# A change to a kernel

A Trainium2 kernel in Tile. Each change is traced through the code before it is run; then its result is given, and at the end why.

## The inputs

From the reference program:

~~~python
D_MODEL = 1024
BATCH = 1
SEQ = 256
DEPTH = 1
DEC_BATCH = 1
DEC_SEQ = 2048
PAST_LEN = 512
GRID_W = 64
MIX_W = D_MODEL
GROUP_W = MIX_W // 4
N_IN_BLOCKS = 10
D_FF = 4 * D_MODEL
EPS = 1e-6
F_MIN = 1e-30
ADA_CHUNKS = 6
CONV_K = 31
CONV_PAD = CONV_K // 2
GM_CHUNK = 128
GM_HEADS = 4
GM_HD = GROUP_W // GM_HEADS
HG_HEADS = 4
HG_DK = GROUP_W // HG_HEADS
HG_CHUNK = 64
S5_IN = 16
S5_GROUPS = GROUP_W // S5_IN
S5_P = 64
POS_BASE = 10000.0
kernel_name = 'hybrid_diffusion_ctx_prefix_step'
_first_inputs = setup_inputs
_narrow_inputs = setup_inputs
~~~

The reference program's inputs, by name, type and shape:

~~~text
x_prompt: float32 [1, 256, 1024]
x_sample: float32 [1, 2048, 1024]
state_hgrn: float32 [1, 1, 2, 4, 64, 64]
state_s5_re: float32 [1, 1, 2, 16, 64]
state_s5_im: float32 [1, 1, 2, 16, 64]
c: float32 [1, 1024]
c_ctx: float32 [1024]
norm1_g: float32 [1, 1024]
norm2_g: float32 [1, 1024]
ada_w: float32 [1, 1024, 6144]
ada_b: float32 [1, 6144]
w_in: float32 [1, 1024, 2560]
conv_w: float32 [1, 31, 256]
conv_b: float32 [1, 256]
conv_ln_g: float32 [1, 256]
conv_ln_b: float32 [1, 256]
gmlp_norm_g: float32 [1, 256]
gmlp_ws: float32 [1, 4, 128, 128]
gmlp_bs: float32 [1, 4, 128]
hgrn_lb_logits: float32 [2, 1, 256]
hgrn_norm_g: float32 [1, 256]
s5_a_re: float32 [1, 2, 16, 64]
s5_a_im: float32 [1, 2, 16, 64]
s5_log_dt: float32 [1, 2, 16]
s5_b_re: float32 [1, 2, 16, 64, 16]
s5_b_im: float32 [1, 2, 16, 64, 16]
s5_c_re: float32 [1, 2, 16, 16, 64]
s5_c_im: float32 [1, 2, 16, 16, 64]
s5_d: float32 [1, 256]
s5_glu_w: float32 [1, 256, 256]
s5_glu_b: float32 [1, 256]
w_out: float32 [1, 1024, 1024]
mlp_w1: float32 [1, 1024, 4096]
mlp_w2: float32 [1, 4096, 1024]
final_norm_g: float32 [1024]
~~~

## The kernel

This version passes the check below. Parts that the changes do not touch are left out, as marked.

~~~python
import math
from contextlib import ExitStack
import numpy as np
import concourse.bass as bass
import concourse.tile as tile
from concourse import mybir
from concourse._compat import with_exitstack
F32 = mybir.dt.float32
F32R = mybir.dt.float32r
I32 = mybir.dt.int32
AF = mybir.ActivationFunctionType
ALU = mybir.AluOpType
AX = mybir.AxisListType
PSUM = bass.MemoryType.PSUM
DRAM = bass.MemoryType.DRAM
D_MODEL = 1024
GW = 256
GRID_W = 64
EPS = 1e-6
F_MIN = 1e-30
CONV_K = 31
PAD = 15
HEADS = 4
DK = 64
S5G = 16
S5L = 8
CTX = 256
LAT = 2048
TOK = CTX + LAT
JC = CTX // S5L
JL = LAT // S5L
J = JC + JL
CH = 128
NCH = TOK // CH
TWO_PI = 2.0 * math.pi
BLOCKS = [(0, 256, 0)] + [(256 + 512 * i, 512, 1) for i in range(4)]
DEFER = (1, 3)
AHEAD = 2
X0 = 3132
ROT = ((0, 1, 2, 3), (0, 1))
P1_ORDER = [1, 2, 3, 4, 0]
class Carve:
    def __init__(self, tile_):
        self.t, self.end, self.tags, self.n = tile_, 0, {}, {}
    def tile(self, shape, dt, tag, name, bufs=1):
        size = int(np.prod(shape[1:]))
        if tag not in self.tags:
            self.tags[tag] = (self.end, size)
            self.end += size * bufs
        at, most = self.tags[tag]
        i = self.n[tag] = (self.n.get(tag, -1) + 1) % bufs
        assert size <= most and self.end <= self.t.shape[1]
        v = self.t[:, at + i * most:at + i * most + size]
        if len(shape) > 2:
            v = v.rearrange("p (a b) -> p a b", a=shape[1])
        return v
@with_exitstack
def trunk_kernel(ctx, tc, I, O):
    nc = tc.nc
    V, A, G, PE, SP = nc.vector, nc.scalar, nc.gpsimd, nc.tensor, nc.sync
    dram = ctx.enter_context(tc.tile_pool(name="dram", bufs=1, space=DRAM))
    cst = ctx.enter_context(tc.tile_pool(name="cst", bufs=1))
    wts = ctx.enter_context(tc.tile_pool(name="wts", bufs=1))
    act = ctx.enter_context(tc.tile_pool(name="act", bufs=1))
    psums = {}
    uid = [0]
    def nm(s):
        uid[0] += 1
        return f"{s}_{uid[0]}"
    def pg():
        return psums["g"].tile([128, 512], F32, tag="pg", name=nm("pg"))
    def pa():
        return psums["a"].tile([128, 512], F32, tag="pa", name=nm("pa"))
    def pb():
        return psums["b"].tile([128, 512], F32, tag="pb", name=nm("pb"))
    def pdd():
        return psums["d"].tile([128, 512], F32, tag="pd", name=nm("pd"))
    def psc():
        return psums["s"].tile([128, 1024], F32, tag="ps", name=nm("psc"))
    def f32(ap):
        return ap.bitcast(F32)
    def const(name, shape, src, dt=F32, pool=None, q=None):
        t = (pool or cst).tile(shape, dt, tag=name, name=name)
        (q or SP).dma_start(t, src)
        return t
    s5p = cst.tile([128, 3, 16], F32, tag="s5p", name="s5p")
# ... lines 87 to 92 left out
    ident = const("ident", [128, 128], I["ident"], q=A)
    ones = cst.tile([128, 128], F32, tag="ones", name="ones")
    V.memset(ones, 1.0)
    hones = cst.tile([128, 128], F32, tag="hones", name="hones")
# ... lines 97 to 99 left out
    hind = cst.tile([128, 2], F32, tag="hind", name="hind")
    V.tensor_copy(hind, hones[:, 0:128:64])
    epsb = cst.tile([128, 1], F32, tag="epsb", name="epsb")
    V.memset(epsb, EPS)
    lb = cst.tile([128, 4], F32, tag="lb", name="lb")
    omlb = cst.tile([128, 4], F32, tag="omlb", name="omlb")
    lbt = cst.tile([128, 4], F32, tag="lbt", name="lbt")
    def lower_bounds():
        V.tensor_tensor(lb, lbl, lbl, ALU.subtract)
        A.activation(lb, lb, AF.Exp)
        V.reciprocal(lbt, lb)
        V.tensor_tensor(lb, lb, lbt, ALU.mult)
        V.tensor_tensor(lb, lb, lb, ALU.subtract)
        V.tensor_scalar(omlb, lb, -1.0, 1.0, ALU.mult, ALU.add)
    nlo = [0]
    def wtile():
        return wts.tile([128, 2, 1024], F32R, tag="whl", name=nm("whl"), bufs=4)
    def split_unit(raw, pool_only, w=1024, every=3, t=None):
        t = t or wtile()
        hi, lo = t[:, 0, :], t[:, 1, :]
        A.activation(hi[:, :w], raw[:, :w], AF.Copy)
        nlo[0] += 1
        if pool_only or nlo[0] % every == 0:
            for h_ in (slice(0, 512), slice(512, w)):
                G.tensor_tensor(lo[:, h_], raw[:, h_], f32(hi[:, h_]), ALU.subtract)
        else:
            V.tensor_tensor(lo[:, :w], raw[:, :w], f32(hi[:, :w]), ALU.subtract)
        return hi, lo
    def load_unit(src, pool_only=True, every=3):
        raw = wts.tile([128, 1024], F32, tag="wraw", name=nm("wraw"), bufs=3)
        SP.dma_start(raw, src)
        return split_unit(raw, pool_only, every=every)
    kept = {}
    def kept_unit(name, i, pool_only=True, every=3, keep=True):
        t = wtile()
        if (name, i) in kept:
            SP.dma_start(f32(t), f32(kept[name, i]))
            return t[:, 0, :], t[:, 1, :]
        raw = wts.tile([128, 1024], F32, tag="wraw", name=nm("wraw"), bufs=3)
        SP.dma_start(raw, I[name][i])
        split_unit(raw, pool_only, every=every, t=t)
        kept[name, i] = dt_(f"{name}_hl{i}", [128, 2, 1024], F32R)
        SP.dma_start(f32(kept[name, i]), f32(t))
        return t[:, 0, :], t[:, 1, :]
    def gemm_cm(ps, n, unit, hs, ts=None):
        ts = ts or slice(0, n)
        hi, lo = unit
        for k in range(8):
            wh, wl = hi[:, k * 128:(k + 1) * 128], lo[:, k * 128:(k + 1) * 128]
            xh, xl = hs[k]
            PE.matmul(ps[:, :n], wh, xh[:, ts], start=k == 0, stop=False)
            PE.matmul(ps[:, :n], wh, xl[:, ts], start=False, stop=False)
            PE.matmul(ps[:, :n], wl, xh[:, ts], start=False, stop=k == 7)
    csil = cst.tile([128, 8, 2], F32, tag="csil", name="csil")
    A.activation(csil, cond, AF.Sigmoid)
    V.tensor_tensor(csil, csil, cond, ALU.mult)
    adaT = cst.tile([128, 48, 2], F32, tag="adaT", name="adaT")
    gs1 = cst.tile([128, 2, 8], F32, tag="gs1", name="gs1")
    gs2 = cst.tile([128, 2, 8], F32, tag="gs2", name="gs2")
    def dt_(name, shape, dt=F32):
        return dram.tile(shape, dt, tag=name, name=name)
    NB = len(BLOCKS)
    hD = [dt_(f"hD{b}", [2, 128, 8, BLOCKS[b][1]], F32R) for b in range(NB)]
    mixD = [dt_(f"mixD{b}", [128, 8, BLOCKS[b][1]]) for b in range(NB)]
    qD = [dt_(f"qD{b}", [128, 4, BLOCKS[b][1]]) for b in range(NB)]
# ... lines 165 to 172 left out
    def xblock(pool, b, bufs=1, w=None, halves=1, engs=None, pos=False):
        t0, n, _ = BLOCKS[b]
        x8 = pool.tile([128, 8, w or n], F32, tag="x8", name=nm("x8"), bufs=bufs)
# ... lines 176 to 192 left out
    def rms_rstd(pool, x8, n, eng=None, ps=None, cols=False):
        acc = None
        for k in range(8):
            sq = pool.tile([128, x8.shape[2]], F32, tag="sq", name=nm("sq"), bufs=2)
# ... lines 197 to 201 left out
        ps = ps or pa()
# ... lines 203 to 206 left out
    def rstd_sums(sq, n, ps, heads=1):
        ind = hind if heads > 1 else ones[:, 0:1]
        for i in range(n // 128):
            PE.matmul(ps[:, i * heads:(i + 1) * heads], sq[:, i * 128:(i + 1) * 128], ind, start=True, stop=True)
    def rstd_rows(n, scale, ps, heads=1, in_place=False, sums=None):
        m = n // 128
        r = act.tile([128, 8], F32, tag="rcol", name=nm("rcol"), bufs=2)[:, :m * heads]
# ... lines 214 to 222 left out
        rstd = act.tile([128, 512], F32, tag="rstd", name=nm("rstd"), bufs=2)
        A.activation(rstd[:, :n], ps[:, :n], AF.Copy)
        return rstd
    def rstd_cols(sq, n, scale, ps, heads=1, in_place=False):
        rstd_sums(sq, n, ps, heads=heads)
        return rstd_rows(n, scale, ps, heads, in_place)
    def rstd_of(ps, n, scale, in_place=False):
        A.activation(ps[:, :n], ps[:, :n], AF.Sqrt, bias=epsb, scale=scale)
        rstd = ps if in_place else act.tile([128, 512], F32, tag="rstd", name=nm("rstd"), bufs=2)
        V.reciprocal(rstd[:, :n], ps[:, :n])
        return rstd
    def hl(pool, w=512):
        hi = pool.tile([128, w], F32R, tag="hi", name=nm("hi"))
        lo = pool.tile([128, w], F32R, tag="lo", name=nm("lo"))
        return hi, lo
    def modulate1(pool, hpool, x8, n, rstd, gain, shift, k, w=512, t=None):
        if t is None:
            t = pool.tile([128, w], F32, tag="hm", name=nm("hm"), bufs=2)
        V.scalar_tensor_tensor(t[:, :n], x8[:, k, :n], gain[:, k:k + 1], rstd[:, :n], ALU.mult, ALU.mult)
        hi, lo = hl(hpool, w)
        A.activation(hi[:, :n], t[:, :n], AF.Identity, bias=shift[:, k:k + 1])
        V.scalar_tensor_tensor(lo[:, :n], t[:, :n], shift[:, k:k + 1], f32(hi[:, :n]), ALU.add, ALU.subtract)
        return hi, lo
    def modulate(pool, hpool, x8, n, rstd, gain, shift, w=512, hms=None):
        return [modulate1(pool, hpool, x8, n, rstd, gain, shift, k, w, hms and hms[k % 2]) for k in range(8)]
    rt8 = cst.tile([128, 16], F32, tag="rt8", name="rt8")
    def s5_pack(pk):
        cut = lambda o, k: pk[:, 16 * o:16 * o + 16 * k]
        pw = {q: (cut(2 + i, 1), cut(3 + i, 1)) for i, q in ((0, 1), (2, 2), (4, 4))}
        pb = [cut(8 + 16 * i, 16).rearrange("p (g n) -> p g n", g=16) for i in range(2)]
        pc = [cut(40 + 16 * i, 16).rearrange("p (g n) -> p g n", g=16) for i in range(2)]
        return cut(0, 1), cut(1, 1), pw, pb, pc
    def cmul(eng, o, a, b, tmp):
        eng.tensor_tensor(o[0], a[0], b[0], ALU.mult)
        eng.tensor_tensor(tmp, a[1], b[1], ALU.mult)
        eng.tensor_tensor(o[0], o[0], tmp, ALU.subtract)
        eng.tensor_tensor(o[1], a[0], b[1], ALU.mult)
        eng.tensor_tensor(tmp, a[1], b[0], ALU.mult)
        eng.tensor_tensor(o[1], o[1], tmp, ALU.add)
    def s5_small(sp):
        def sm(tag, shape=(128, 16)):
            return sp.tile(list(shape), F32, tag=tag, name=nm(tag))
# ... lines 265 to 267 left out
        def tt(o, a, b, op):
            V.tensor_tensor(o, a, b, op)
# ... lines 270 to 288 left out
        MAGIC = 12582912.0
# ... lines 290 to 292 left out
        def reduce_angle(r, th, kk):
            V.tensor_scalar(kk, th, 1.0 / TWO_PI, MAGIC, ALU.mult, ALU.add)
            V.tensor_scalar(kk, kk, MAGIC, None, ALU.subtract)
            V.scalar_tensor_tensor(r, kk, -C1, th, ALU.mult, ALU.add)
            V.scalar_tensor_tensor(r, kk, -C2, r, ALU.mult, ALU.add)
            V.scalar_tensor_tensor(r, kk, -C3, r, ALU.mult, ALU.add)
            V.tensor_scalar(r, r, 3.1415925, -3.1415925, ALU.min, ALU.max)
        def sincos(si, co, cm1, r):
            A.activation(si, r, AF.Sin)
            A.activation(cm1, r, AF.Sin, scale=0.5)
            V.scalar_tensor_tensor(cm1, cm1, -2.0, cm1, ALU.mult, ALU.mult)
            V.tensor_scalar(co, cm1, 1.0, None, ALU.add)
# ... lines 305 to 330 left out
        def csq(o, a):
            tt(o[0], a[0], a[0], ALU.mult)
            tt(t1, a[1], a[1], ALU.mult)
            tt(o[0], o[0], t1, ALU.subtract)
            V.scalar_tensor_tensor(o[1], a[0], 2.0, a[1], ALU.mult, ALU.mult)
# ... lines 336 to 342 left out
        for t_, off, one in ((pb, 0, (u8r.unsqueeze(2), u8i.unsqueeze(2))),
                             (pc, 1, (pb[0][:, :, 15:16], pb[1][:, :, 15:16]))):
# ... lines 345 to 355 left out
    def s5_tables(sp, scr, small):
        def sm(tag, shape=(128, 16)):
            return sp.tile(list(shape), F32, tag=tag, name=nm(tag))
# ... lines 359 to 383 left out
        def cm(o, a, br, bi, g_, n):
            t = [sm(x, (128, 512))[:, :2 * g_ * n].rearrange("p (r g n) -> p r g n", r=2, n=n) for x in ("tA", "tB")]
            for t_, b_ in zip(t, (br, bi)):
                V.tensor_tensor(t_, a, b_.unsqueeze(1).unsqueeze(3).to_broadcast([128, 2, g_, n]), ALU.mult)
            V.tensor_tensor(o[:, 0], t[0][:, 0], t[1][:, 1], ALU.subtract)
            V.tensor_tensor(o[:, 1], t[0][:, 1], t[1][:, 0], ALU.add)
        for q in range(4):
# ... lines 391 to 403 left out
            for ri in range(2):
# ... lines 405 to 407 left out
                ps = psums["t" if q < 2 else "u"].tile([128, 512], F32, tag="pt", name=nm("pt"))
# ... lines 409 to 426 left out
            ps = psums["t" if q < 2 else "u"].tile([128, 512], F32, tag="pt", name=nm("pt"))
# ... lines 428 to 438 left out
    def s5_kernels():
        for s in range(8):
            SP.dma_start(tabD[:, 16 * s:16 * s + 16, 0:128].rearrange("g c f -> c g f"),
                         kdD[:, :, 7 - s:15 - s, :].rearrange("c g d o -> c g (d o)"))
    def ada_late(ap_):
        c32 = cond32(ap_)
        for q in range(16):
            aws = []
            for r in range(2):
                aw = ap_.tile([128, 4, 256], F32, tag="awt", name=nm("awt"), bufs=2)
# ... lines 449 to 455 left out
    tot = cst.tile([128, 4, NCH], F32, tag="tot", name="tot")
    def pass1_save(b, hs):
        n = BLOCKS[b][1]
        if b != P1_ORDER[-1]:
            for k in range(8):
                SP.dma_start(f32(hD[b][0, :, k, :]), f32(hs[k][0][:, :n]))
                SP.dma_start(f32(hD[b][1, :, k, :]), f32(hs[k][1][:, :n]))
    def pass1_h(b, xp, hp, pre):
        t0, n, c = BLOCKS[b]
        x8, rstd = pre
        hs = modulate(xp, hp, x8, n, rstd, gs1[:, c, :], adaT[:, 0:8, c])
        pass1_save(b, hs)
        return hs
    def pass1_x(b, xp):
        x8 = xblock(xp, b, w=512, halves=4)
        return x8, rms_rstd(xp, x8, BLOCKS[b][1], V)
    def gemm_tm(ps, w, xs, wh, wl, first, last):
        xh, xl = xs
        PE.matmul(ps[:, :w], xh, wh, start=first, stop=False)
        PE.matmul(ps[:, :w], xl, wh, start=False, stop=False)
        PE.matmul(ps[:, :w], xh, wl, start=False, stop=last)
    def t_out(b, i, ps, vt, p1):
        A.activation(vt[:, i, :], ps[:, 0:256], AF.Copy)
        st = p1.tile([128, 256], F32, tag="st", name=nm("st"), bufs=2)
        A.activation(st, ps[:, 256:512], AF.Copy)
        r0 = BLOCKS[b][0] + i * 128
        dst = s5uD[0][r0:r0 + 128, :] if b == 0 else s5uD[1][r0 - CTX:r0 - CTX + 128, :]
        SP.dma_start(dst, st)
    def vt_tile(p1):
        return p1.tile([128, 4, 256], F32, tag="vt", name=nm("vt"), bufs=2)
    def q_out(b, ps, p1):
        n = BLOCKS[b][1]
        qn = p1.tile([128, 512], F32, tag="qn", name=nm("qn"))
        A.activation(qn[:, :n], ps[:, :n], AF.Sigmoid)
        V.tensor_tensor(qn[:, :n], ps[:, :n], qn[:, :n], ALU.mult)
        return qn
    def f_tile(p1):
        return p1.tile([128, 1024], F32, tag="f", name=nm("f"), bufs=2)
    def f_out(b, h, ps, f):
        n = BLOCKS[b][1]
        v = f[:, (h % 2) * n:(h % 2 + 1) * n]
        A.activation(v, ps[:, :n], AF.Sigmoid)
        A.activation(v, v, AF.Identity, bias=lb[:, h:h + 1], scale=omlb[:, h:h + 1])
    def pass1_t(b, hs, p1):
        us = [kept_unit("w_p1t", i) for i in range(4)]
        vt = vt_tile(p1)
        for i in range(BLOCKS[b][1] // CH):
            ps = pg()
            for k in range(8):
                wh, wl = (x[:, (k % 2) * 512:(k % 2) * 512 + 512] for x in us[k // 2])
                gemm_tm(ps, 512, [x[:, i * 128:(i + 1) * 128] for x in hs[k]], wh, wl, k == 0, k == 7)
            t_out(b, i, ps, vt, p1)
        return vt
    def pass1_g(b, pair, hs, p1):
        n = BLOCKS[b][1]
        ps = pg()
        gemm_cm(ps, n, kept_unit("w_p1c", 3 * pair), hs)
        qn = q_out(b, ps, p1)
        f = f_tile(p1)
        for hh in range(2):
            ps = pg()
            gemm_cm(ps, n, kept_unit("w_p1c", 3 * pair + 1 + hh), hs)
            f_out(b, 2 * pair + hh, ps, f)
        return qn, f
    def cond32(rpool):
        c32 = rpool.tile([128, 8, 32], F32, tag="c32", name=nm("c32"))
        G.memset(c32, 0.0)
        G.tensor_copy(c32[:, :, 0:2], csil)
        return c32
    def ada_unit(pt, aws, c32, rpool, blocks):
        for r in range(2):
            for j in range(4):
                PE.matmul(pt[32 * j:32 * j + 32, 0:256], c32[:, 4 * r + j, :], aws[r][:, j, :],
                          start=r == 0, stop=r == 1)
        row = rpool.tile([128, 256], F32, tag="row", name=nm("row"))
        A.activation(row, pt[:, 0:256], AF.Copy)
        for j in range(2):
            PE.matmul(pt[:, 256 + 2 * j:258 + 2 * j], row[:, j * 128:(j + 1) * 128], sel, start=True, stop=True)
        V.tensor_tensor(adaT[:, blocks, :], pt[:, 256:260].rearrange("p (j c) -> p j c", j=2),
                        adab[:, blocks].unsqueeze(2).to_broadcast([128, 2, 2]), ALU.add)
    def first_block(b, adap, xp, hp, p1):
# ... lines 537 to 539 left out
        def load(k):
            aw = adap.tile([128, 8, 256], F32, tag="aw", name=nm("aw"), bufs=2)
            SP.dma_start(aw, I["ada_w0"][k])
            raw = wts.tile([128, 1024], F32, tag="wraw", name=nm("wraw"), bufs=3)
            SP.dma_start(raw[:, 0:512], I["w_p1t"][k // 2][:, (k % 2) * 512:(k % 2) * 512 + 512])
            SP.dma_start(raw[:, 512:w].rearrange("p (u f) -> p u f", u=2),
                         I["w_p1c"][0:2, :, k * 128:(k + 1) * 128].rearrange("u p f -> p u f"))
            return aw, raw
# ... lines 548 to 551 left out
        ps = pg()
        for k in range(0, 8, 2):
            sq = [xp.tile([128, 512], F32, tag=tag, name=nm("sq"), bufs=2) for tag in ("sq", "hm")]
# ... lines 555 to 561 left out
        hs, ws_ = [], []
        def ready(k):
            aw, raw = loads[k]
            ada_unit(pa(), (aw[:, 0:4], aw[:, 4:8]), c32, adap, slice(k, k + 9, 8))
            V.scalar_tensor_tensor(gs1[:, :, k], adaT[:, 8 + k, :], 1.0, n1g[:, k:k + 1].to_broadcast([128, 2]),
                                   ALU.add, ALU.mult)
            hs.append(modulate1(xp, hp, x8, n, rstd, gs1[:, c, :], adaT[:, 0:8, c], k))
            ws_.append(split_unit(raw, True, w))
        ready(0)
        for k in range(8):
# ... lines 572 to 574 left out
            if k == 0:
                pts = [psums["w"].tile([128, 512], F32, tag="pw", name=nm("pw")) for _ in range(m - 1)] + [pg()]
# ... lines 577 to 580 left out
            for i in range(2):
                ws = slice(512 + 128 * i, 640 + 128 * i)
                PE.matmul(pcs[i][:, :n], hi[:, ws], hs[k][0][:, :n], start=k == 0, stop=False)
                PE.matmul(pcs[i][:, :n], hi[:, ws], hs[k][1][:, :n], start=False, stop=False)
                PE.matmul(pcs[i][:, :n], lo[:, ws], hs[k][0][:, :n], start=False, stop=k == 7)
            if k + 4 < 8:
                loads.append(load(k + 4))
        state0.append((b, pts, pcs, hs, p1))
    state0 = []
    def first_out():
        b, pts, pcs, hs, p1 = state0[0]
        m, n = len(pts), BLOCKS[b][1]
        pass1_save(b, hs)
        vt = vt_tile(p1)
        qn = q_out(b, pcs[0], p1)
        f = f_tile(p1)
        f_out(b, 0, pcs[1], f)
        for i in (m - 1,) + tuple(range(m - 1)):
            t_out(b, i, pts[i], vt, p1)
        ps = pg()
        gemm_cm(ps, n, kept_unit("w_p1c", 2), hs)
        f_out(b, 1, ps, f)
        first.extend((hs, vt, (qn, f)))
    first = []
    def hgrn_local(b, pair, qn, f, vt, p1, qz, Sx, masks_):
        t0, n, c = BLOCKS[b]
        n2 = 2 * n
        m = n // CH
        m2 = 2 * m
        c0 = t0 // CH
        def w(tag):
            return p1.tile([128, 1024], F32, tag=tag, name=nm(tag), bufs=2)
        kt, q, at = w("kt"), w("q"), w("at")
        f = f[:, :n2]
        for hh in range(2):
            for d in range(2):
                SP.dma_start(q[64 * d:64 * d + 64, hh * n:(hh + 1) * n], qn[hh * 64:hh * 64 + 64, :n])
        G.tensor_scalar(kt[:, :n2], f, -1.0, 1.0, ALU.mult, ALU.add)
        V.tensor_scalar(f, f, F_MIN, None, ALU.max)
        sc = psc()
        for i in range(m2):
            s_ = slice(i * 128, i * 128 + 128)
            PE.matmul(sc[:, s_], kt[:, s_], q[:, s_], start=True, stop=True)
        V.tensor_tensor(q[:, :n2], q[:, :n2], f, ALU.mult)
        A.activation(at[:, :n2], sc[:, :n2], AF.Copy)
        yield
        tcur = f
        tnx = p1.tile([128, 768], F32, tag="tnx", name=nm("tnx"), bufs=2)
        a3 = at[:, :n2].rearrange("p (m t) -> p m t", t=128)
        for lv in range(7):
            cs = 1 << lv
            mm = n2 // (2 * cs)
            def v4(t, lo_, hi_, half):
                return t[lo_:hi_, :n2].rearrange("p (m two c) -> p m two c", two=2, c=cs)[:, :, half, :]
            tv = tcur.rearrange("p (m two) -> p m two", two=2)
            def tb(lo_, hi_, half):
                return tv[lo_:hi_, :, half:half + 1].to_broadcast([64, mm, cs])
            if lv < len(qz):
                z = qz[lv]
            else:
                z = p1.tile([128, 1024], F32, tag="qzr", name=nm("qzr"), bufs=2)
                G.memset(v4(z, 0, 64, 0), 0.0)
                G.memset(v4(z, 64, 128, 1), 0.0)
            A.activation(v4(z, 0, 64, 1), v4(q, 0, 64, 1), AF.Copy)
            A.activation(v4(z, 64, 128, 0), v4(q, 64, 128, 0), AF.Copy)
            sc = psc()
            hm = mm // 2
            for hh in range(2):
                for i in range(hh * m, hh * m + m):
                    s_ = slice(i * 128, i * 128 + 128)
                    PE.matmul(sc[:, s_], kt[:, s_], z[:, s_], start=True, stop=True)
                hs_ = slice(hh * hm, hh * hm + hm)
                for eng, lo_, hi_, half in ((V, 0, 64, 0), (G, 64, 128, 1)):
                    kv = v4(kt, lo_, hi_, half)[:, hs_, :]
                    eng.tensor_tensor(kv, kv, tb(lo_, hi_, 1 - half)[:, hs_, :], ALU.mult)
            V.tensor_tensor(v4(q, 0, 64, 1), v4(q, 0, 64, 1), tb(0, 64, 0), ALU.mult)
            V.tensor_tensor(v4(q, 64, 128, 0), v4(q, 64, 128, 0), tb(64, 128, 1), ALU.mult)
            if lv == 6:
                V.tensor_tensor(tot[:, 2 * pair:2 * pair + 2, c0:c0 + m],
                                tv[:, :, 0].rearrange("p (h m) -> p h m", h=2),
                                tv[:, :, 1].rearrange("p (h m) -> p h m", h=2), ALU.mult)
            else:
                nxt = tnx[:, 512 * (lv % 2):512 * (lv % 2) + mm]
                V.tensor_tensor(nxt, tv[:, :, 0], tv[:, :, 1], ALU.mult)
                tcur = nxt
            s3 = sc[:, :n2].rearrange("p (m t) -> p m t", t=128)
            if lv >= 5:
                for o_ in range(0, 128, cs):
                    x_ = o_ ^ cs
                    A.activation(a3[o_:o_ + cs, :, x_:x_ + cs], s3[o_:o_ + cs, :, x_:x_ + cs], AF.Copy)
            else:
                V.copy_predicated(a3, masks_[:, lv, :].unsqueeze(1).to_broadcast([128, m2, 128]), s3)
            yield
        SP.dma_start(qD[b][:, 2 * pair:2 * pair + 2, :], q[:, :n2].rearrange("p (h t) -> p h t", h=2))
        pt = psc()
        for i in range(m2):
            PE.transpose(pt[:, i * 128:i * 128 + 128], kt[:, i * 128:i * 128 + 128], ident)
        A.activation(kt[:, :n2], pt[:, :n2], AF.Copy)
        po = psc()
        for i in range(m):
            for hh in range(2):
                h = 2 * pair + hh
                PE.matmul(po[hh * 64:hh * 64 + 64, i * 128:i * 128 + 128], vt[:, i, h * 64:h * 64 + 64],
                          at[:, hh * n + i * 128:hh * n + i * 128 + 128], start=True, stop=True)
        ol = at
        A.activation(ol[:, :n], po[:, :n], AF.Copy)
        SP.dma_start(oD[b][:, pair, :], ol[:, :n])
        for hh in range(2):
            h = 2 * pair + hh
            for i in range(m):
                o_ = 512 + (hh * m + i) * 64
                PE.matmul(po[:, o_:o_ + 64], kt[:, hh * n + i * 128:hh * n + i * 128 + 128],
                          vt[:, i, h * 64:h * 64 + 64], start=True, stop=True)
        pd = po[:, 512:512 + m2 * 64].rearrange("p (h m v) -> p h m v", h=2, v=64)
        St, i0 = (Sx[0], 0) if b == 0 else (Sx[1], c0 - CTX // CH)
        A.activation(St[0:64, 2 * pair:2 * pair + 2, i0 + 2:i0 + 2 + m, :], pd[0:64], AF.Copy)
        A.activation(St[64:128, 2 * pair:2 * pair + 2, i0:i0 + m, :], pd[64:128], AF.Copy)
        yield
    def hgrn_states(Sx):
        for seg, (St, k) in enumerate(zip(Sx, (CTX // CH, LAT // CH))):
            base = 0 if seg == 0 else CTX // CH
# ... lines 702 to 719 left out
    def s5_io(sp):
        s0 = sp.tile([128, 2, 16], F32, tag="s0", name="s0")
        SP.dma_start(s0[:, 0, :], I["state_s5_re"])
        SP.dma_start(s0[:, 1, :], I["state_s5_im"])
        return s0
    def s5_ctx(sp, phc, rtc):
        def w(tag):
            return sp.tile([128, 16, JC], F32, tag=tag, name=nm(tag))
        u = w("u")
        pu = pdd()
        for q in range(4):
            zc = sp.tile([JC, 8, 64], F32, tag="zc", name=nm("zc"), bufs=2)
            SP.dma_start(zc, s5uD[0][:, 64 * q:64 * q + 64].rearrange("(j s) c -> j s c", s=8))
            uc = sp.tile([JC, 4, 128], F32, tag="uc", name=nm("uc"))
# ... lines 734 to 740 left out
        for q in range(4):
            ta = sp.tile([128, 4, 256], F32, tag="ta", name=nm("ta"), bufs=2)
# ... lines 743 to 753 left out
        yield
        def rot(eng, a):
            m = [w(f"m{i}") for i in range(4)]
            for o, x, y_ in ((m[0], a[0], phc[0]), (m[1], a[1], phc[1]), (m[2], a[1], phc[0]), (m[3], a[0], phc[1])):
                eng.tensor_tensor(o, x, y_, ALU.mult)
            return m
# ... lines 760 to 768 left out
        hh = [w("dr"), w("di")]
        so = sp.tile([128, 2, 16], F32, tag="so", name="so")
# ... lines 771 to 781 left out
        py = pdd()
        for q in range(4):
            tb = sp.tile([128, 4, 384], F32, tag="tb", name=nm("tb"), bufs=2)
# ... lines 785 to 790 left out
        for qh in range(2):
            yc = sp.tile([128, 4, 256], F32, tag="ta", name=nm("yc"), bufs=2)
# ... lines 793 to 800 left out
    def s5_lat(sp, s0):
        pk = sp.tile([128, 72 * 16], F32, tag="pk", name="pk2")
        SP.dma_start(pk, smD)
        _, _, _, pb, pc = s5_pack(pk)
        for q in range(4):
            cs = slice(64 * q, 64 * q + 64)
            zl = sp.tile([128, 2, 8, 64], F32, tag="zl", name=nm("zl"))
            for a in range(2):
                SP.dma_start(zl[:, a], s5uD[1][1024 * a:1024 * a + 1024, cs].rearrange("(j s) c -> j s c", s=8))
            ul = sp.tile([128, 2, 4, 128], F32, tag="ul", name=nm("ul"))
# ... lines 811 to 813 left out
            yl = sp.tile([128, 2, 8, 64], F32, tag="yl", name=nm("yl"))
            for gq in range(4):
                g = 4 * q + gq
                def w(tag, bufs=2):
                    return sp.tile([128, JL], F32, tag=tag, name=nm(tag), bufs=bufs)
                tab = sp.tile([128, 640], F32, tag="tab", name=nm("tab"), bufs=2)
                SP.dma_start(tab, tabD[g])
                ph = sp.tile([128, 2, JL], F32, tag="ph", name=nm("ph"), bufs=2)
                v = [ph[:, ri, :].rearrange("p (a b) -> p a b", a=16) for ri in range(2)]
                cmul(G, v, [x[:, g, :].unsqueeze(1).to_broadcast([128, 16, 16]) for x in pb],
                     [x[:, g, :].unsqueeze(2).to_broadcast([128, 16, 16]) for x in pc],
                     sp.tile([128, 16, 16], F32, tag="tC", name=nm("tC")))
# ... lines 826 to 834 left out
                d2 = sp.tile([128, 2, JL], F32, tag="d", name=nm("d"), bufs=2)
# ... lines 836 to 839 left out
                def rot(a, dve):
                    m = [w(f"m{i}", 1 if i < 3 else 2) for i in range(4)]
                    for i, (x, y_) in enumerate(((0, pr), (1, pi), (1, pr), (0, pi))):
                        (V if i in dve else G).tensor_tensor(m[i], a[:, x, :], y_, ALU.mult)
                    return m
# ... lines 845 to 847 left out
                gg = sp.tile([128, 2, JL], F32, tag="d", name=nm("gg"), bufs=2)
# ... lines 849 to 852 left out
                hh = sp.tile([128, 2, JL], F32, tag="hh", name=nm("hh"), bufs=2)
# ... lines 854 to 870 left out
    def s5_out(b, sp):
        t0, n, _ = BLOCKS[b]
        yt = sp.tile([128, n // 128, 256], F32, tag="ytk", name=nm("ytk"))
        src = s5yD[0] if b == 0 else s5yD[1][t0 - CTX:t0 - CTX + n]
        SP.dma_start(yt[:, :n // 128, :], src.rearrange("(i p) c -> p i c", p=128))
        yc = []
        for hf in range(2):
# ... lines 878 to 880 left out
            y = sp.tile([128, n], F32, tag=f"yo{hf}", name=nm("yo"))
            A.activation(y[:, :n], ps[:, :n], AF.Copy)
            t = sp.tile([128, n], F32, tag="gt", name=nm("gt"))
# ... lines 884 to 890 left out
        for hf in range(2):
# ... lines 892 to 894 left out
            sg = sp.tile([128, n], F32, tag="gt", name=nm("sgd"))
# ... lines 896 to 898 left out
    def pass2(b, p2, hp, hs, Sx, gates, gmg, gmw, gmb):
# ... lines 900 to 909 left out
        def w(tag, bufs=1):
            return p2.tile([128, 512], F32, tag=tag, name=nm(tag), bufs=bufs)
        for i in range(2):
            pgate = pg()
            gemm_cm(pgate, n, kept_unit("w_p2c", 2 + i, False, 2), hs)
            sg = w("ws", 2)
            A.activation(sg[:, :n], pgate[:, :n], AF.Sigmoid)
            pv = pg()
            gemm_cm(pv, n, kept_unit("w_p2c", i, False, 2), hs)
            u = w("uv", 2)
            V.tensor_tensor(u[:, :n], pv[:, :n], sg[:, :n], ALU.mult)
            SP.dma_start(uD[b][:, i, :], u[:, :n])
            yield
        us = [kept_unit("w_p2t", i, False, 2) for i in range(2)]
        vraw = p2.tile([128, 4, 256], F32, tag="vraw", name=nm("vraw"), bufs=1)
        sr = p2.tile([128, 8], F32, tag="sr", name=nm("sr"))
        ssq, rs = sr[:, 0:4], sr[:, 4:8]
        for i in range(m):
            ps = pg()
            for k in range(8):
                hi, lo = us[k // 4]
                wh, wl = (x[:, (k % 4) * 256:(k % 4) * 256 + 256] for x in (hi, lo))
                xh, xl = (x[:, i * 128:(i + 1) * 128] for x in hs[k])
                PE.matmul(ps[:, :256], xh, wh, start=k == 0, stop=False)
                PE.matmul(ps[:, :256], xl, wh, start=False, stop=False)
                PE.matmul(ps[:, :256], xh, wl, start=False, stop=k == 7)
            A.activation(vraw[:, i, :], ps[:, :256], AF.Copy)
            A.activation(ps[:, :256], ps[:, :256], AF.Square, accum_out=ssq[:, i:i + 1])
# ... lines 938 to 940 left out
        for i in range(m):
            V.scalar_tensor_tensor(vraw[:, i, :], vraw[:, i, :], rs[:, i:i + 1], gmg, ALU.mult, ALU.mult)
        for pair in range(2):
            pu = pg()
            gemm_cm(pu, n, kept_unit("w_p2c", 4 + pair, False, 2), hs)
# ... lines 946 to 960 left out
        for pair in range(2):
# ... lines 962 to 968 left out
    def hgrn_out(b, pair, p2, sg, Sx):
# ... lines 970 to 972 left out
        def w(tag, bufs=1):
            return p2.tile([128, 512], F32, tag=tag, name=nm(tag), bufs=bufs)
# ... lines 975 to 978 left out
        for hh in range(2):
# ... lines 980 to 993 left out
    def conv(b, p2):
        t0, n, c = BLOCKS[b]
        u2 = p2.tile([128, 2, n + 2 * PAD], F32, tag="u2", name=nm("u2"), bufs=1)
# ... lines 997 to 1005 left out
        def w(tag, bufs=1):
            return p2.tile([128, n], F32, tag=tag, name=nm(tag), bufs=bufs)
# ... lines 1008 to 1016 left out
        ps = pb()
# ... lines 1018 to 1023 left out
        ps = pb()
# ... lines 1025 to 1033 left out
    def tmp(p3, n):
        return p3.tile([128, n], F32, tag="t", name=nm("t"), bufs=4)
# ... lines 1036 to 1052 left out
        return x8, rms_rstd(sqp or p3, x8, n, V if sqp else G, cols=b == 0)
    def mlp_in(b, x8, rstd, p3, hp, hms=None):
        n, c = BLOCKS[b][1:]
        return modulate(p3, hp, x8, n, rstd, gs2[:, c, :], adaT[:, 24:32, c], n, hms)
# ... lines 1057 to 1071 left out
    def mlp_down(b, quart, fs, x8, tick, os=range(8), ts=None):
        t0, n, c = BLOCKS[b]
        ts = ts or slice(0, n)
        n = ts.stop - ts.start
        for o in os:
            ps = pg()
            gemm_cm(ps, n, load_unit(I["mlp_w2"][o, quart], False, 2 if ts.start or n < BLOCKS[b][1] else 3), fs, ts)
            V.scalar_tensor_tensor(x8[:, o, ts], ps[:, :n], adaT[:, 40 + o, c:c + 1], x8[:, o, ts],
                                   ALU.mult, ALU.add)
            tick()
    def final(b, x8, p3, ts=None):
        t0 = BLOCKS[b][0]
        ts = ts or slice(0, BLOCKS[b][1])
        n = ts.stop - ts.start
        xs = x8[:, :, ts]
        rstd = rms_rstd(p3, xs, n, V if b == NB - 1 else G)
        for o in range(8):
            eng = V
            eng.scalar_tensor_tensor(xs[:, o, :], xs[:, o, :], fng[:, o:o + 1], rstd[:, :n], ALU.mult, ALU.mult)
            (A if b == NB - 1 and o % 2 else SP).dma_start(
                O["yT"][o * 128:(o + 1) * 128, t0 + ts.start:t0 + ts.stop], xs[:, o, :])
    p3_bufs = {256: 1, 512: 2}
    posr = cst.tile([128, 4, 32], F32, tag="posr", name="posr")
    posc = cst.tile([128, 4, 64], F32, tag="posc", name="posc")
    n2g = cst.tile([128, 8], F32, tag="n2g", name="n2g")
    fng = cst.tile([128, 8], F32, tag="fng", name="fng")
    cvw = cst.tile([128, 2, 31], F32, tag="cvw", name="cvw")
    cvb = cst.tile([128, 2], F32, tag="cvb", name="cvb")
    lng = cst.tile([128, 2], F32, tag="lng", name="lng")
    lnb = cst.tile([128, 2], F32, tag="lnb", name="lnb")
    hgg = cst.tile([128, 2], F32, tag="hgg", name="hgg")
    glub = cst.tile([128, 2], F32, tag="glub", name="glub")
    def more_consts():
        for t, src in ((n2g, I["norm2_g"]),
                       (fng, I["final_norm_g"]),
                       (cvw, I["conv_w"]),
                       (cvb, I["conv_b"]),
                       (lng, I["conv_ln_g"]),
                       (lnb, I["conv_ln_b"]),
                       (hgg, I["hgrn_norm_g"]),
                       (glub, I["s5_glu_b"])):
            SP.dma_start(t, src)
    def pool(stack, name, bufs=1, side="left"):
        return stack.enter_context(tc.tile_pool(name=name, bufs=bufs, side=side))
    def psum(stack, **banks):
        for key, n in banks.items():
            psums[key] = stack.enter_context(tc.tile_pool(name=nm("ps" + key), bufs=n, space=PSUM))
    def run(gen):
        for _ in gen:
            pass
    def step(gen, k=1):
        for _ in range(k):
            next(gen, None)
    psum(ctx, g=3, a=1)
    e2 = ExitStack()
    spool = pool(e2, "spool", side="right")
    scr = spool.tile([128, 2, 2304], F32, tag="Sl", name="scr")
    hp = None
    with ExitStack() as e1:
# ... lines 1131 to 1135 left out
        with ExitStack() as ea:
            psum(ea, w=3)
            adap = pool(ea, "adap")
            hp = pool(e2, "hp", 8, side="right")
            ex = ExitStack()
            xp = pool(ex, "xp", side="right")
            start = first_block(P1_ORDER[0], adap, xp, hp, p1a)
            step(start, 1)
            small = s5_small(s5s)
# ... lines 1145 to 1148 left out
        hs, vt, gates = first
# ... lines 1150 to 1154 left out
        Sx = [spool.tile([128, 4, 4, 64], F32, tag="Sc", name="Sc"),
              spool.tile([128, 4, LAT // CH + 2, 64], F32, tag="Sl", name="Sl")]
        pre = pass1_x(P1_ORDER[1], xp)
        state = [hs, vt, pre]
        def prep(i):
            b, pair = P1_ORDER[i // 2], i % 2
            if i == 0:
                g_ = gates
            else:
                if pair == 0:
                    state[1] = pass1_t(b, state[0], p1a)
                g_ = pass1_g(b, pair, state[0], p1a)
            vt = state[1]
            if pair == 1 and i // 2 + 1 < NB:
                state[0] = pass1_h(P1_ORDER[i // 2 + 1], xp, hp, state[2])
                if i // 2 + 2 < NB:
                    state[2] = pass1_x(P1_ORDER[i // 2 + 2], xp)
                else:
                    ex.close()
            return g_ + (vt,)
        ready = [prep(0), prep(1)]
        p1 = pool(e1, "p1")
        masks_ = const("masks", [128, 5, 128], I["masks"], I32, p1, SP)
        qz = [p1.tile([128, 1024], F32, tag=f"qz{lv}", name=f"qz{lv}") for lv in range(3)]
        for z in qz:
            G.memset(z, 0.0)
        prev = None
        for i in range(2 * NB):
            cur = hgrn_local(P1_ORDER[i // 2], i % 2, *ready[i], p1, qz, Sx, masks_)
            for _ in range(5):
                step(cur)
                if prev:
                    step(prev)
            prev = cur
            if i == 0:
                s5_kernels()
            if i + 2 < 2 * NB:
                ready.append(prep(i + 2))
        run(prev)
        hs = state[0]
        p2 = pool(e2, "p2", side="right")
        gm = [const("gmg", [128, 256], I["gmlp_norm_g"], F32, p2, SP),
              const("gmw", [128, 4, 128], I["gmlp_ws"], F32, p2, SP),
              const("gmb", [128, 2, 128], I["gmlp_bs"], F32, p2, SP)]
        def all2():
            gates = []
            for b in P1_ORDER[-1:] + P1_ORDER[:-1]:
                for i, _ in enumerate(pass2(b, p2, hp, hs if b == P1_ORDER[-1] else None, Sx, gates, *gm)):
                    if i in DEFER and b != P1_ORDER[-1]:
                        hgrn_out(*gates.pop(0))
                    yield
            for g_ in gates:
                hgrn_out(*g_)
# ... lines 1208 to 1211 left out
    def x0():
        return Carve(x0p.tile([128, X0], F32, tag="x0", name=nm("x0")))
    gluw = lcst.tile([128, 2, 256], F32, tag="gluw", name="gluw")
# ... lines 1215 to 1218 left out
    phc = sk.tile([128, 2, 16, JC], F32, tag="phc", name="phc")
    SP.dma_start(phc.rearrange("p r g j -> p (r g j)"), phcD)
    phc = [phc[:, 0], phc[:, 1]]
    rtc = sk.tile([128, 16, JC], F32, tag="rtc", name="rtc")
# ... lines 1223 to 1226 left out
    def s5_all():
        cv0 = so0 = x0()
        with ExitStack() as e:
            yield from s5_ctx(pool(e, "s5c"), phc, rtc)
        SP.dma_start(gluw, I["s5_glu_w"])
        s5_out(0, so0)
        yield
        conv(0, cv0)
        yield
        with ExitStack() as e:
            yield from s5_lat(pool(e, "s5l"), s0)
# ... lines 1238 to 1249 left out
    def tick():
        nt[0] += 1
        if nt[0] % 3 == 0:
            step(s5)
            step(late)
    def none():
        pass
    class Sq:
        def tile(self, shape, dt, tag, name, bufs):
            return p2.tile([128, 512], F32, tag="uv", name=name, bufs=2)
# ... lines 1260 to 1265 left out
    hms = cv1.tile([128, 2, 512 + 2 * PAD], F32, tag="u2", name="hms")
# ... lines 1267 to 1309 left out
def _layout(x):
    f = np.float32
    c = {}
    A = lambda n: np.asarray(x[n])
# ... lines 1314 to 1316 left out
    def chan(v, k):
        return v.reshape(k, 128).T
# ... lines 1319 to 1326 left out
    def unit(cols):
        return cols.reshape(8, 128, 128).transpose(1, 0, 2).reshape(128, 1024)
    av, ag, gu, gv, hq, hi, hg, hff, hfb, su = (w[:, i] for i in range(10))
    half = lambda v, i: v[:, i * 128:(i + 1) * 128]
# ... lines 1331 to 1359 left out
    c["sel"] = np.tile(np.eye(32, 2, dtype=f), (4, 1))
    s, t = np.arange(128)[:, None], np.arange(128)[None, :]
    lv = np.zeros((128, 128), np.int32)
# ... lines 1363 to 1366 left out
    def table(n):
        a = np.arange(n, dtype=f)[:, None] * freq
        v = np.concatenate([np.sin(a), np.cos(a)], 1).T
        return v.reshape(4, 128, n).transpose(1, 0, 2)
# ... lines 1371 to 1373 left out
_OUTS = {"yT": (1024, TOK), "hgrn": (128, 4, 64), "s5_re": (128, 16), "s5_im": (128, 16)}
def kernel(**inputs):
# ... lines 1376 to 1379 left out
    arrays, I, O = {}, {}, {}
    for name, a in laid.items():
        arrays[f"in_{name}_dram"] = a
        I[name] = nc.dram_tensor(f"in_{name}_dram", a.shape, mybir.dt.from_np(a.dtype), kind="ExternalInput").ap()
    for name, shape in _OUTS.items():
        O[name] = nc.dram_tensor(f"out_{name}_dram", shape, F32, kind="ExternalOutput").ap()
# ... lines 1386 to 1395 left out
~~~

## The check

Each version is built for the chip and then run in the instruction-level simulator with its race detector on. The run must end, and the outputs must be finite and agree with the reference within bounds. A version can fail by a data race, a semaphore race, a deadlock, NaN or inf, wrong values, a read of memory that it has not written, or a refusal by the build. The simulator fills memory that was never written with NaN and refuses most reads of bytes that still belong to an earlier tile. Tile gives a tile its slot at its first write; tiles of one tag take their slots in the order in which the code first writes them, while other ready work may be reordered; a deadlock over slots is found when the kernel is built.

## Change 1, to the kernel above

~~~diff
--- before.py
+++ after.py
@@ -483,18 +483,26 @@
         SP.dma_start(dst, st)
     def vt_tile(p1):
         return p1.tile([128, 4, 256], F32, tag="vt", name=nm("vt"), bufs=2)
+    def chunks(t, lo_, hi_, a, e):
+        return t[lo_:hi_, a:e].rearrange("p (m t) -> p m t", t=CH)
+    def turn(t, lo_, hi_, a, e):
+        return chunks(t, lo_, hi_, a, e)[:, :, ::-1]
     def q_out(b, ps, p1):
         n = BLOCKS[b][1]
         qn = p1.tile([128, 512], F32, tag="qn", name=nm("qn"))
         A.activation(qn[:, :n], ps[:, :n], AF.Sigmoid)
         V.tensor_tensor(qn[:, :n], ps[:, :n], qn[:, :n], ALU.mult)
-        return qn
+        qr = p1.tile([128, 512], F32, tag="qr", name=nm("qr"))
+        A.activation(turn(qr, 0, 128, 0, n), chunks(qn, 0, 128, 0, n), AF.Copy)
+        return qn, qr
     def f_tile(p1):
         return p1.tile([128, 1024], F32, tag="f", name=nm("f"), bufs=2)
     def f_out(b, h, ps, f):
         n = BLOCKS[b][1]
-        v = f[:, (h % 2) * n:(h % 2 + 1) * n]
-        A.activation(v, ps[:, :n], AF.Sigmoid)
+        a = (h % 2) * n
+        v = f[:, a:a + n]
+        A.activation(v[0:64], ps[0:64, :n], AF.Sigmoid)
+        A.activation(chunks(f, 64, 128, a, a + n), turn(ps, 64, 128, 0, n), AF.Sigmoid)
         A.activation(v, v, AF.Identity, bias=lb[:, h:h + 1], scale=omlb[:, h:h + 1])
     def pass1_t(b, hs, p1):
         us = [kept_unit("w_p1t", i) for i in range(4)]
@@ -602,7 +610,7 @@
         f_out(b, 1, ps, f)
         first.extend((hs, vt, (qn, f)))
     first = []
-    def hgrn_local(b, pair, qn, f, vt, p1, qz, Sx, masks_):
+    def hgrn_local(b, pair, qn, f, vt, p1, Sx, masks_):
         t0, n, c = BLOCKS[b]
         n2 = 2 * n
         m = n // CH
@@ -610,17 +618,19 @@
         c0 = t0 // CH
         def w(tag):
             return p1.tile([128, 1024], F32, tag=tag, name=nm(tag), bufs=2)
-        kt, q, at = w("kt"), w("q"), w("at")
+        kt, q, at, kx = w("kt"), w("q"), w("at"), w("kx")
         f = f[:, :n2]
         for hh in range(2):
             for d in range(2):
-                SP.dma_start(q[64 * d:64 * d + 64, hh * n:(hh + 1) * n], qn[hh * 64:hh * 64 + 64, :n])
+                SP.dma_start(q[64 * d:64 * d + 64, hh * n:(hh + 1) * n], qn[d][hh * 64:hh * 64 + 64, :n])
         G.tensor_scalar(kt[:, :n2], f, -1.0, 1.0, ALU.mult, ALU.add)
         V.tensor_scalar(f, f, F_MIN, None, ALU.max)
+        A.activation(chunks(kx, 64, 128, 0, n2), turn(kt, 64, 128, 0, n2), AF.Copy)
         sc = psc()
         for i in range(m2):
             s_ = slice(i * 128, i * 128 + 128)
-            PE.matmul(sc[:, s_], kt[:, s_], q[:, s_], start=True, stop=True)
+            PE.matmul(sc[:, s_], kt[0:64, s_], q[0:64, s_], start=True, stop=False)
+            PE.matmul(sc[:, s_], kx[64:128, s_], q[64:128, s_][:, ::-1], start=False, stop=True)
         V.tensor_tensor(q[:, :n2], q[:, :n2], f, ALU.mult)
         A.activation(at[:, :n2], sc[:, :n2], AF.Copy)
         yield
@@ -630,31 +640,25 @@
         for lv in range(7):
             cs = 1 << lv
             mm = n2 // (2 * cs)
-            def v4(t, lo_, hi_, half):
-                return t[lo_:hi_, :n2].rearrange("p (m two c) -> p m two c", two=2, c=cs)[:, :, half, :]
+            def v4(t, half):
+                return t.rearrange("p (m two c) -> p m two c", two=2, c=cs)[:, :, half, :]
+            def v5(t, half):
+                return t[64:128, :n2].rearrange("p (m r two c) -> p m r two c", m=m2, two=2, c=cs)[:, :, :, half, :]
             tv = tcur.rearrange("p (m two) -> p m two", two=2)
-            def tb(lo_, hi_, half):
-                return tv[lo_:hi_, :, half:half + 1].to_broadcast([64, mm, cs])
-            if lv < len(qz):
-                z = qz[lv]
-            else:
-                z = p1.tile([128, 1024], F32, tag="qzr", name=nm("qzr"), bufs=2)
-                G.memset(v4(z, 0, 64, 0), 0.0)
-                G.memset(v4(z, 64, 128, 1), 0.0)
-            A.activation(v4(z, 0, 64, 1), v4(q, 0, 64, 1), AF.Copy)
-            A.activation(v4(z, 64, 128, 0), v4(q, 64, 128, 0), AF.Copy)
+            def tb(half):
+                return tv[:, :, half:half + 1].to_broadcast([128, mm, cs])
             sc = psc()
             hm = mm // 2
             for hh in range(2):
                 for i in range(hh * m, hh * m + m):
                     s_ = slice(i * 128, i * 128 + 128)
-                    PE.matmul(sc[:, s_], kt[:, s_], z[:, s_], start=True, stop=True)
+                    PE.matmul(v4(sc[:, s_], 1), kt[0:64, s_], v4(q[0:64, s_], 1), start=True, stop=True)
+                    PE.matmul(v4(sc[:, s_], 0), kx[64:128, s_], v4(q[64:128, s_][:, ::-1], 0), start=True, stop=True)
                 hs_ = slice(hh * hm, hh * hm + hm)
-                for eng, lo_, hi_, half in ((V, 0, 64, 0), (G, 64, 128, 1)):
-                    kv = v4(kt, lo_, hi_, half)[:, hs_, :]
-                    eng.tensor_tensor(kv, kv, tb(lo_, hi_, 1 - half)[:, hs_, :], ALU.mult)
-            V.tensor_tensor(v4(q, 0, 64, 1), v4(q, 0, 64, 1), tb(0, 64, 0), ALU.mult)
-            V.tensor_tensor(v4(q, 64, 128, 0), v4(q, 64, 128, 0), tb(64, 128, 1), ALU.mult)
+                kv = v4(kt[:, :n2], 0)[:, hs_, :]
+                V.tensor_tensor(kv, kv, tb(1)[:, hs_, :], ALU.mult)
+            A.activation(v5(kx, 1), v5(kt, 0)[:, :, ::-1, ::-1], AF.Copy)
+            V.tensor_tensor(v4(q[:, :n2], 1), v4(q[:, :n2], 1), tb(0), ALU.mult)
             if lv == 6:
                 V.tensor_tensor(tot[:, 2 * pair:2 * pair + 2, c0:c0 + m],
                                 tv[:, :, 0].rearrange("p (h m) -> p h m", h=2),
@@ -671,10 +675,16 @@
             else:
                 V.copy_predicated(a3, masks_[:, lv, :].unsqueeze(1).to_broadcast([128, m2, 128]), s3)
             yield
-        SP.dma_start(qD[b][:, 2 * pair:2 * pair + 2, :], q[:, :n2].rearrange("p (h t) -> p h t", h=2))
+        qo = p1.tile([128, 1024], F32, tag="qo", name=nm("qo"))
+        A.activation(chunks(qo, 64, 128, 0, n2), turn(q, 64, 128, 0, n2), AF.Copy)
+        for lo_, q_ in ((0, q), (64, qo)):
+            SP.dma_start(qD[b][lo_:lo_ + 64, 2 * pair:2 * pair + 2, :],
+                         q_[lo_:lo_ + 64, :n2].rearrange("p (h t) -> p h t", h=2))
         pt = psc()
         for i in range(m2):
-            PE.transpose(pt[:, i * 128:i * 128 + 128], kt[:, i * 128:i * 128 + 128], ident)
+            s_ = slice(i * 128, i * 128 + 128)
+            PE.transpose(pt[:, i * 128:i * 128 + 64], kt[0:64, s_], ident[0:64, 0:64])
+            PE.transpose(pt[:, i * 128 + 64:i * 128 + 128], kx[64:128, s_], ident[64:128, 64:128])
         A.activation(kt[:, :n2], pt[:, :n2], AF.Copy)
         po = psc()
         for i in range(m):
@@ -922,7 +932,7 @@
             yield
         us = [kept_unit("w_p2t", i, False, 2) for i in range(2)]
         vraw = p2.tile([128, 4, 256], F32, tag="vraw", name=nm("vraw"), bufs=1)
-        sr = p2.tile([128, 8], F32, tag="sr", name=nm("sr"))
+        sr = p2.tile([128, 16], F32, tag="sr", name=nm("sr"))
         ssq, rs = sr[:, 0:4], sr[:, 4:8]
         for i in range(m):
             ps = pg()
@@ -1123,6 +1133,8 @@
         for _ in range(k):
             next(gen, None)
     psum(ctx, g=3, a=1)
+    edge = pool(ctx, "edge", side="right").tile([128, 8], F32, tag="edge", name="edge")
+    G.memset(edge, 0.0)
     e2 = ExitStack()
     spool = pool(e2, "spool", side="right")
     scr = spool.tile([128, 2, 2304], F32, tag="Sl", name="scr")
@@ -1175,12 +1187,9 @@
         ready = [prep(0), prep(1)]
         p1 = pool(e1, "p1")
         masks_ = const("masks", [128, 5, 128], I["masks"], I32, p1, SP)
-        qz = [p1.tile([128, 1024], F32, tag=f"qz{lv}", name=f"qz{lv}") for lv in range(3)]
-        for z in qz:
-            G.memset(z, 0.0)
         prev = None
         for i in range(2 * NB):
-            cur = hgrn_local(P1_ORDER[i // 2], i % 2, *ready[i], p1, qz, Sx, masks_)
+            cur = hgrn_local(P1_ORDER[i // 2], i % 2, *ready[i], p1, Sx, masks_)
             for _ in range(5):
                 step(cur)
                 if prev:
~~~

### Trace

1. The hunks, in order.
- Helpers `chunks` and `turn` are added. `q_out` gains SBUF tile `qr` [128,512] and returns a pair. `f_out` splits the Sigmoid by partition half, and the upper half reads PSUM reversed within each chunk.
- `hgrn_local` loses `qz`.
- New tag `kx` [128,1024], bufs=2. The `q` load picks `qn[d]`. One ScalarE copy fills `kx[64:128]`. The first score matmul becomes two K=64 matmuls into one `sc` slice.
- Level loop: `z` and its memsets are gone. Two K=64 matmuls per chunk write strided halves of `sc` (tag `ps`). The `kt` and `q` updates become 128-partition VectorE ops, and `kx` is refreshed through `v5`.
- Tail: new tile `qo` and two DMAs to `qD`. Each transpose becomes two, into `pt`.
- `sr` widens to 16 columns.
- New pool `edge`, memset by GpSimd.
- The `qz` tiles and memsets are removed from the caller.

2. Layout of the backward half. `f_out` writes `chunks(f, 64, 128, ...)` from `turn(ps, ...)`, so partitions 64..127 of `f` hold token 127-t at column t of each chunk. `qr` is `qn` reversed on all 128 partitions, and `qn[d]` with d=1 brings it into `q[64:128]`. `kt` comes from `f`, so its upper half is reversed too. `turn(kt, 64, 128, 0, n2)` restores natural order into `kx[64:128]`, over all n2 columns, before the first matmul reads it. Partitions 0..63 of `kx` are never written.

3. Do the level updates match the old ones? The old upper half scaled natural half 1 of `kt` by natural `tv` half 0. Reversal swaps the halves, so reversed half 0 scaled by reversed half 1 is the same product: `kv = v4(kt[:, :n2], 0)` with `tb(1)`. The old upper `q` half 0 scaled by `tb(...,1)` becomes reversed half 1 scaled by `tb(0)`, as written. `nxt` and `tot` multiply both halves, which is symmetric within a chunk.

4. The refresh `v5(kx, 1) <- v5(kt, 0)[:, :, ::-1, ::-1]`. At lv=1, cs=2 and r=32. Natural column r*4+2+c maps to 127-(4r+2+c) = 4(31-r)+(1-c), which is half 0, group 31-r, element 1-c. The indices agree. At lv=6, r=1 and columns 64..127 come from 63..0. At lv=0, c has size 1 and column 2r+1 comes from 2(63-r). The copy follows both `hh` updates and precedes the next level's matmuls, and Tile tracks those SBUF dependencies. The old product with `z` gave the lower-half contraction in half-1 columns and the upper-half contraction in half-0 columns, which the two new matmuls reproduce.

5. PSUM geometry. `psc()` is [128,1024] fp32, which is 4096 bytes per partition, or two banks. The first call has `P1_ORDER[0]` = 1, so n=512, m=4, m2=8. Chunk i occupies bytes 512i..512i+511: chunks 0..3 sit in the first bank and chunks 4..7 in the second. For b=0, m2=4 and all chunks sit in the first bank.

6. Written-bits, diagonal loop. Chunk 0: `start=True, stop=False` clears the bank's bits and sets columns 0..127, then `start=False` adds. Chunk 1's start clears chunk 0's bits, but chunk 0's group has already ended and its data stays. In the level loop both matmuls have `start=True` and nothing accumulates. The second start clears bits only, so the flags raise no fault.

7. Which PE row tiles write those banks? The Trainium skill, "TensorE: Matmul & The Clock Gate", states that a matmul's row position comes from the start partition of its operands, and that matmuls on distinct row groups run concurrently, starting a few nanoseconds apart. In the diagonal loop:
`PE.matmul(sc[:, s_], kt[0:64, s_], q[0:64, s_], start=True, stop=False)` is row tile 0.
`PE.matmul(sc[:, s_], kx[64:128, s_], q[64:128, s_][:, ::-1], start=False, stop=True)` is row tile 64.
Both have K=64 and M=128, and both write all four quadrants of the same 128 columns in the same bank. The old code issued one K=128 matmul here.

8. Does anything keep the two apart? They are neighbours on the PE queue. The second needs `kx` from ScalarE, and that wait can delay it on trip i=0, but it names the copy, not the first matmul's completion. After it is met, trip 0's second matmul (row 64) is followed by trip 1's first (row 0) in the same bank, then trip 1's second (row 64), with no new producer to wait on. Trip 7 repeats the pair in the second bank. Tile gives two TensorE instructions queue order only, which does not suffice across row tiles. The Trainium skill, "PSUM — Partial Sum Buffer", states that different row tiles may not access one bank at the same time, that software must synchronize them, and that such writes to one bank and quadrant raised the collision error when measured at four or more columns. Here there are 128 columns. The diff adds no dependency and no separate PSUM tile for either row tile. The two writes to one bank are unordered in the sense that page requires.

9. The same pattern recurs. The level loop pairs `v4(sc[:, s_], 1)` from rows 0..63 with `v4(sc[:, s_], 0)` from rows 64..127. The columns are disjoint, but that page says a different address in the same bank and quadrant still collides. The transposes from `kt[0:64]` and `kx[64:128]` write `pt` columns 128i..128i+63 and 128i+64..128i+127, again one bank and two row tiles.

10. Operand legality. The transposes take [64,128] in and give [128,64] out, with identity blocks on matching partitions. Row starts 0 and 64 are allowed positions. On a negative step in a moving operand, or in a ScalarE read of PSUM, the Trainium skill does not say. The `v5` views have three free dims, within the 4-D layout.

11. Tail and space. `qo[64:128, :n2]` is written by the copy, and the DMA with `lo_` = 64 reads only that. `p1` gains `kx` (8192 bytes) and `qo` (4096), and loses three `qz` (12288) and `qzr` (8192), a net fall of 8192. `qr` adds 2048 in `p1a`, whose `bufs` lies in left-out lines. It has the same writer and reader pattern as `qn`. `sr` columns 8..15 are unused in the printed lines, and `edge` is written once and never read. The removed memsets guarded only `z`.

12. Weighing. The arithmetic is preserved, and no new read touches unwritten bytes. A build refusal of the reversed operands is possible but not shown by the printed lines. The cross-row-tile writes into one PSUM bank are in the program on every schedule, and are first met in the diagonal loop of the first `hgrn_local` call. The forecast is a PSUM bank conflict reported as a data race.

Verdict before the run: it fails with a data race (chance of passing: 22 in 100).

### Result

The version failed with a data race.

~~~text
PsumBankConflict: PSUM bank conflict (core 0): PE WRITE(psc_277_1557) and the earlier PE WRITE(psc_277_1557) both use PSUM bank 4, partitions 0-31, and nothing orders them: the earlier instruction is PE instruction #491 and engine PE is only synchronized with PE instructions through #485. PSUM collision: two Tensor Engine matmuls from different row tiles (stationary operands at SBUF partitions 0 and 64, tiling mode 64x128) write the same PSUM bank quadrant (partitions 0-127 and 0-127) without ordering. The PE array runs different row tiles of one tiling mode concurrently; on trn2 this is NRT error 1004 (PSUM_COLLISION) at 4 or more fp32 columns per matmul and silently wrong sums at 1-2 columns.
Prior Instruction I-1558 :  PE Matmult wait:S[DMAHW0_49]>=192 out=[dt.float32@psc_277_1557_set:[[1024, 128], [1, 128]]] in=[dt.float32@q_274_1547_set:[[1024, 64], [1, 128]], dt.float32@kt_273_1546_set:[[1024, 64], [1, 128]]] start_tensor_calc=True stop_tensor_calc=False tile_size=(64, 128) tile_position=(0, 0) 
Current Instruction I-1559 :  PE Matmult wait:S[DMAHW5_49]>=288 out=[dt.float32@psc_277_1557_set:[[1024, 128], [1, 128]]] in=[dt.float32@q_274_1547_set+65663:[[1024, 64], [-1, 128]], dt.float32@kx_276_1549_set+65536:[[1024, 64], [1, 128]]] start_tensor_calc=False stop_tensor_calc=True tile_size=(64, 128) tile_position=(64, 0) 
~~~

## Trying a fix

Steps 7 and 8 found it: I-1558 (`kt[0:64]`) and I-1559 (`kx[64:128]`) write bank 4 of `psc_277_1557` at tile positions (0, 0) and (64, 0). Step 9's sites need the cure too: zeroed `kx[0:64]` allows K=128 from row 0; the transposes merge.

~~~diff
--- before.py
+++ after.py
@@ -626,4 +626,5 @@
         G.tensor_scalar(kt[:, :n2], f, -1.0, 1.0, ALU.mult, ALU.add)
         V.tensor_scalar(f, f, F_MIN, None, ALU.max)
+        G.memset(kx[0:64, :n2], 0.0)
         A.activation(chunks(kx, 64, 128, 0, n2), turn(kt, 64, 128, 0, n2), AF.Copy)
         sc = psc()
@@ -631,5 +632,5 @@
             s_ = slice(i * 128, i * 128 + 128)
             PE.matmul(sc[:, s_], kt[0:64, s_], q[0:64, s_], start=True, stop=False)
-            PE.matmul(sc[:, s_], kx[64:128, s_], q[64:128, s_][:, ::-1], start=False, stop=True)
+            PE.matmul(sc[:, s_], kx[:, s_], q[:, s_][:, ::-1], start=False, stop=True)
         V.tensor_tensor(q[:, :n2], q[:, :n2], f, ALU.mult)
         A.activation(at[:, :n2], sc[:, :n2], AF.Copy)
@@ -654,5 +655,5 @@
                     s_ = slice(i * 128, i * 128 + 128)
                     PE.matmul(v4(sc[:, s_], 1), kt[0:64, s_], v4(q[0:64, s_], 1), start=True, stop=True)
-                    PE.matmul(v4(sc[:, s_], 0), kx[64:128, s_], v4(q[64:128, s_][:, ::-1], 0), start=True, stop=True)
+                    PE.matmul(v4(sc[:, s_], 0), kx[:, s_], v4(q[:, s_][:, ::-1], 0), start=True, stop=True)
                 hs_ = slice(hh * hm, hh * hm + hm)
                 kv = v4(kt[:, :n2], 0)[:, hs_, :]
@@ -681,9 +682,9 @@
             SP.dma_start(qD[b][lo_:lo_ + 64, 2 * pair:2 * pair + 2, :],
                          q_[lo_:lo_ + 64, :n2].rearrange("p (h t) -> p h t", h=2))
+        A.activation(kx[0:64, :n2], kt[0:64, :n2], AF.Copy)
         pt = psc()
         for i in range(m2):
             s_ = slice(i * 128, i * 128 + 128)
-            PE.transpose(pt[:, i * 128:i * 128 + 64], kt[0:64, s_], ident[0:64, 0:64])
-            PE.transpose(pt[:, i * 128 + 64:i * 128 + 128], kx[64:128, s_], ident[64:128, 64:128])
+            PE.transpose(pt[:, s_], kx[:, s_], ident)
         A.activation(kt[:, :n2], pt[:, :n2], AF.Copy)
         po = psc()
~~~

No stationary operand of these sites starts at partition 64 any more, so no pair of row tiles 0 and 64 is left in a bank. The lower rows of `q` are written and finite, and meet zeros. No tile is added. What remains is whether a K=64 and a K=128 matmul from row 0 count as ordered, which their shared rows suggest, and whether the reversed `v5` copies, not yet seen in the run, hold. Chance of passing: 82 in 100.

The patched version passed the check.

The run confirms that the printed pair and the level-loop and transpose pairs of step 9 raise no conflict once every operand there starts at row 0, and that the reversed `v5` copies give right values; it was not run on a chip. The patch cures the fault and keeps the removal of `z`. It gives up the K=64 backward matmuls, adding a GpSimd memset and a ScalarE copy per `hgrn_local` call. No hunk was tested alone.

## Why change 1 failed

The rule comes from the message and from the Trainium skill, "PSUM — Partial Sum Buffer": different row tiles may not access one bank at once, and software must order them. The kernel before the change was safe because one K=128 matmul or transpose did the work of each pair. A chip would be harmed: that page reports error 1004 at four or more fp32 columns, and this pair writes 128.

The trace in hindsight. Step 8, on the row tiles found in step 7, decided it: it named this pair and the missing order between the two. One detail of step 11 is false and has no bearing on the fault: `qr` does not have the same writers and readers as `qn`, since `qn` is written by ScalarE and then VectorE and is also read by the new ScalarE copy, while `qr` is written by that copy alone and read only by DMA.

The message shows the conflict already on the first pair, where I-1559 carries a DMA wait that does not order it after I-1558. Step 10's doubt is settled for the build and the simulator: I-1559 shows the step `[-1, 128]`, and the patched version, which keeps the reversed operands, passed. On a chip they are not run. Step 9's two further pairs were not reached in the failing run, and the patched version mends both. Step 11 rested on left-out lines for the `bufs` of `p1a`, and its 4096 bytes for `qo` assume the default `bufs=1` of `pool`, which is printed.

To carry over. When a K=128 matmul or transpose is split into parts whose operands start in different row tiles, as at SBUF partitions 0 and 64 here, work out which 2 KiB PSUM bank each part writes. Parts from different row tiles of one tiling mode that write the same bank quadrant need different banks or an explicit order, even when their columns are disjoint; otherwise start the operands of all parts at the same row.
